# A change to a kernel

A Trainium2 kernel in raw Bass. Each change is traced through the code before it is run; then its result is given, and at the end why.

## The inputs

From the reference program:

~~~python
D_MODEL = 1024
BATCH = 1
SEQ = 512
DEPTH = 2
DEC_BATCH = 1
DEC_SEQ = 32
PAST_LEN = 256
CHUNK = 64
Q_BLOCK = 128
EPS = 1e-6
H_A = 8
A_NOPE = 64
A_ROPE = 32
A_V = 64
Q_LORA = 384
KV_LORA = 256
ROPE_THETA = 10000.0
H_B = 8
D_B = 64
H_C = 8
D_C = 64
H_IDX = 8
D_IDX = 64
TOPK_MAX = 256
NUM_BUCKETS = 32
MAX_DISTANCE = 256
N_BRANCH = 3
MIX_W = 512
D_FF = 2816
IN_SPLITS = (Q_LORA, KV_LORA, A_ROPE,
             H_B * D_B, H_B * D_B, H_B * D_B,
             H_C * D_C, D_C, D_C, H_IDX * D_IDX, D_IDX, H_IDX,
             D_MODEL, D_MODEL, D_MODEL)
IN_OFFSETS = tuple(int(o) for o in np.cumsum(IN_SPLITS)[:-1])
N_IN = int(sum(IN_SPLITS))
kernel_name = 'hybrid_mla_stickbreak_dsa_stream'
_drawn_inputs = setup_inputs
def setup_inputs(seed: int = 0) -> dict:
    key = jax.random.key(seed)
    ks = jax.random.split(key, 24)
    def nrm(k, shape, scale):
        return jax.random.normal(k, shape, jnp.float32) * scale
    def gain(k, shape):
        return 1.0 + 0.02 * jax.random.normal(k, shape, jnp.float32)
    return {
        'x_prompt': nrm(ks[0], (BATCH, SEQ, D_MODEL), 1.0),
        'x_sample': nrm(ks[1], (DEC_BATCH, DEC_SEQ, D_MODEL), 1.0),
        'cache_mla_ckv': nrm(ks[2], (DEPTH, DEC_BATCH, PAST_LEN, KV_LORA), 1.0),
        'cache_mla_krope': nrm(ks[3], (DEPTH, DEC_BATCH, PAST_LEN, A_ROPE), 1.0),
        'cache_sb_k': nrm(ks[4], (DEPTH, DEC_BATCH, PAST_LEN, H_B, D_B), 1.0),
        'cache_sb_v': nrm(ks[5], (DEPTH, DEC_BATCH, PAST_LEN, H_B, D_B), 1.0),
        'cache_dsa_k': nrm(ks[6], (DEPTH, DEC_BATCH, PAST_LEN, D_C), 1.0),
        'cache_dsa_v': nrm(ks[7], (DEPTH, DEC_BATCH, PAST_LEN, D_C), 1.0),
        'cache_dsa_kidx': nrm(ks[8], (DEPTH, DEC_BATCH, PAST_LEN, D_IDX), 1.0),
        'rel_bias': nrm(ks[9], (NUM_BUCKETS, H_C), 0.3),
        'ffn_pre_gain': gain(ks[10], (DEPTH, 2, D_MODEL)),
        'w_ffn_up': nrm(ks[11], (DEPTH, 2, D_MODEL, 2 * D_FF), D_MODEL ** -0.5),
        'w_ffn_down': nrm(ks[12], (DEPTH, 2, D_FF, D_MODEL), D_FF ** -0.5),
        'ffn_post_gain': gain(ks[13], (DEPTH, 2, D_MODEL)),
        'mix_pre_gain': gain(ks[14], (DEPTH, D_MODEL)),
        'w_in': nrm(ks[15], (DEPTH, D_MODEL, N_IN), D_MODEL ** -0.5),
        'mla_q_norm': gain(ks[16], (DEPTH, Q_LORA)),
        'w_mla_uq': nrm(ks[17], (DEPTH, Q_LORA, H_A * (A_NOPE + A_ROPE)), Q_LORA ** -0.5),
        'mla_kv_norm': gain(ks[18], (DEPTH, KV_LORA)),
        'w_mla_ukv': nrm(ks[19], (DEPTH, KV_LORA, H_A * (A_NOPE + A_V)), KV_LORA ** -0.5),
        'w_branch': nrm(ks[20], (DEPTH, N_BRANCH, MIX_W, D_MODEL), MIX_W ** -0.5),
        'w_o': nrm(ks[21], (DEPTH, D_MODEL, D_MODEL), D_MODEL ** -0.5),
        'mix_post_gain': gain(ks[22], (DEPTH, D_MODEL)),
    }
def setup_inputs(seed=0):
    import zlib
    import numpy as np
    out = dict(_drawn_inputs(seed))
    spreads = {}
    factors = {'mla_q_norm': 6.367, 'mla_kv_norm': 2.973}
    for name, (base, spread) in spreads.items():
        noise = np.random.default_rng([zlib.crc32(name.encode()), seed]).standard_normal(out[name].shape)
        drawn = base * np.exp(spread * noise) if base else spread * noise
        out[name] = __import__('jax').numpy.asarray(drawn.astype(out[name].dtype))
    for name, factor in factors.items():
        out[name] = (out[name] * factor).astype(out[name].dtype)
    return out
~~~

## The kernel

This version passes the check below. Parts that the changes do not touch are left out, as marked.

~~~python
import math
from contextlib import ExitStack
import numpy as np
import concourse.bass as bass
from concourse import mybir
F32 = mybir.dt.float32
F32R = mybir.dt.float32r
BF16 = mybir.dt.bfloat16
ALU = mybir.AluOpType
ACT = mybir.ActivationFunctionType
AX_X = mybir.AxisListType.X
P = 128
DEPTH, D, D_FF = 2, 1024, 2816
SEQ, NEW, PAST = 512, 32, 256
TOK = SEQ + NEW
HALF = TOK // 2
# ... lines 17 to 20 left out
H, DH, ROPE = 8, 64, 32
Q_LORA, KV_LORA = 384, 256
MIX = H * DH
KD, KF = D // P, D_FF // P
# ... lines 25 to 30 left out
SCALE_A = (64 + 32) ** -0.5
# ... lines 32 to 36 left out
NSLOT = 4
# ... lines 38 to 41 left out
CH_A, CH_M, CH_B = 0, CH_FFN, CH_FFN + CH_MIX
PC_FFN = 2 * KF + 2 * KD
PC_MIX = 30 + 48 + 8
PC_A, PC_M, PC_B = 0, PC_FFN, PC_FFN + PC_MIX
PC_LAYER = 2 * PC_FFN + PC_MIX
PIECE = 1408
T_FFN = (2 * KF + KD) // 2
T_MIX = 26
T_LAYER = 2 * T_FFN + T_MIX
T_A, T_M, T_B = 0, T_FFN, T_FFN + T_MIX
NORMS = {"pre_a": (0, 0, 8), "post_a": (1, 8, 8), "mix": (2, 16, 8), "q": (3, 24, 3), "kv": (4, 27, 2),
# ... lines 53 to 58 stand in the diff
N_HP = 4
N_BP = N_HP * NBLK
N_BU = N_BP + 3
MASK_AT = [0, 128, 384, 768, 1280]
MASK_W = [128, 256, 384, 512, W_S]
ACC_AT = {1: 1024, 2: 1280, 4: 1664, 3: 2176}
def mixer_tiles():
# ... lines 66 to 74 left out
FILL = [(n, a, b) for n, spans in enumerate(FILLS) for a, b in spans]
TILES = mixer_tiles()
assert len(TILES) == 2 * T_MIX
TILE = {name: i for i, name in enumerate(TILES)}
MIX_CHUNKS = ([("w_in", i, 2048, TILES[2 * i + 1]) for i in range(3)]
# ... lines 80 to 82 left out
              + [("w_mg", 3 * n + b, 1536, m) for m, (b, n) in enumerate(MERGES)]
# ... lines 84 to 89 left out
PIECE_OF = {t: i for i, t in enumerate(TILES[:7])} | {t: 11 + i for i, t in enumerate(TILES[9:28])} | {f"wo{n}": 78 + n for n in range(KD)}
VA_KEYS = [(0, 1), (2, 3), (4, 5), (6,)]
def build(nc, d):
    with ExitStack() as ctx:
# ... lines 94 to 97 left out
        PS = ctx.enter_context(nc.psum_tensor("PS", [P, 8, 512], F32))
        xT = sb("xT", [P, KD, TOK])
# ... lines 100 to 108 left out
        sq = sb("sq", [P, 2, TOK])
        rstd = sb("rstd", [P, TOK])
        eps_c = sb("eps_c", [P, 1])
# ... lines 112 to 115 left out
        sums = sb("sums", [P, 2, 2])
        rinv = sb("rinv", [P, 2, 4])
        ARENA = 35400
        arena_at = nc.sbuf_base
        arena = sb("arena", [P, ARENA])
        ones, neg_ones, neg_tri, ident, sb_mask, chunk_mask = (cst[:, i, :] for i in range(6))
        def region_r(name, at, *shape):
            return nc.alloc_sbuf_tensor_at(name, [P, *shape], F32R, offset=arena_at + 4 * at)
        def region(at, *shape):
            n = int(np.prod(shape))
            v = arena[:, at:at + n]
            if len(shape) == 2:
                v = v.rearrange("p (a b) -> p a b", a=shape[0])
            return v
        act_h = region_r("act_h", 0, KF, TOK)
        act_l = region_r("act_l", KF * TOK, KF, TOK)
        y_f = region(2 * KF * TOK, KD, TOK)
        u_l = region_r("u_l", 2 * KF * TOK, KD, TOK)
        piece_h = region_r("piece_h", (ARENA - 2 * PIECE) // 8 * 8, 2, PIECE)
        gate_s = sq
        piece_m = region_r("piece_m", ARENA - 2048, 2, 1024)
        u_norm_m = region(23448, KD, TOK)
        u_lm = region_r("u_lm", 23448, KD, TOK)
        VB = region(0, 7, 512)
        VC = region(3584, 7, DH)
        kC = region(4032, NKEY)
        qC = region(4832, 4, TOK)
        qB = region(7008, 4, TOK)
        kB = region(9184, 4, NKEY)
        kr = region(12384, NKEY)
        msk = arena[:, 13536:13536 + 784].bitcast(BF16)
        ckv = region(14320, KKV, NKEY)
        qI = region(15920, 4, SEQ + P)
        ql = region(15920, KQ, TOK)
        rope_t = region(17552, TOK)
        kI = region(18480, NKEY)
        wI = region(19280, 5, H)
        x_flat = xT[:].rearrange("p a b -> p (a b)")
        rel = x_flat[:, 0:1024].rearrange("p (a b) -> p a b", a=2)
        rstd_kv = xT[:, 0, :]
        acc = x_flat
        topw, eqv, cum = (x_flat[:, 2688 + 512 * i:3200 + 512 * i] for i in range(3))
        vw_f = region(22296, SEQ + P)
        kr_raw = region(22296, 2, TOK)
        sb_s = region(17552, 2, 1664)
        sb_a = region(20880, 2, 1280)
        sb_s3 = region(28952, 2, 512)
        sb_e = [sq[:, :, 0:512], region(27928, 2, 512)]
        VA = region(0, 7, 512)
        kA = region(9184, 4, NKEY)
        qAr = region(20184, 2, TOK)
        qAn = region(21272, 4, TOK)
        probs = [region(14320, 2, 512), region(30280, 2, 512), region(31304, 2, 512)]
        probT = [region(15344, 2, 512), region(16368, 2, 512)]
        T5 = region(17552, 4, 512)
        T5s = region(19600, 2, W_S)
        topw_tab = region(28288, NREL)
        onehot = region(NREL, NREL)
        relb = region(2 * NREL, H)
        ident_b, sb_mask_b, chunk_mask_b = (
            nc.alloc_sbuf_tensor_at(name, [P, P], BF16, offset=arena_at + 4 * at)
            for name, at in (("ident_b", 13184), ("sb_mask_b", 13312), ("chunk_mask_b", 27800)))
        o_l = [region_r(f"o_l{b}", at, 4, TOK) for b, at in enumerate((21272, 7008, 4832))]
        o_h = [region_r(f"o_h{b}", at, 4, TOK) for b, at in enumerate((11360, 27928, 13536))]
# ... lines 180 to 190 stand in the diff
            "merge_ready", "merge_step", "gate_done", "gate_out", "br_done", "br_out", "x_saved", "x_back", "init_ready", "tab_ps", "tab_sb", "u_norm", "u_high",
            "w_high", "w_low", "half_read", "gate_step", "v_step", "split", "split_c", "vw_turned", "rows_ki", "silu_done", "ropes_in", "masks_ready")}
        done = [sem("tile_done0"), sem("tile_done1")]
        vacated = [sem("tile_vacated0"), sem("tile_vacated1")]
        loaded = [sem(f"slot_loaded{i}") for i in range(NSLOT)]
        blk = ctx.enter_context(nc.Block())
        def alone(eng):
            eng.nop(nofuse=True)
        def unit(u):
            return PS[:, 2 * u:2 * u + 2, :]
        def g_of(l, c):
            return gain[:, l, c:c + 1]
# ... lines 203 to 236 left out
        def _(sp):
            sp.dma_start(xT[:], d["x"]).then_inc(S["x_in"], 16)
# ... lines 239 to 250 left out
            def ffn(l, ab, t0, c0, after):
                w0 = ab * KF
                with sp.Fori(0, 4) as i:
                    for j in range(4):
                        consumed(l, 1, t0 + i * 4 + j)
                        load(one("w_up", l, w0 + i * 4 + j + 4), 2048, c0 + j)
                for f in range(16, KF - 4):
                    consumed(l, 1, t0 + f)
                    load(one("w_up", l, w0 + f + 4), 2048, c0 + f)
# ... lines 260 to 272 left out
            def mixer(l):
                sp.wait_ge(S["xnew"], l * 24 + 16)
                sp.dma_start(d["xs"], xT[:]).then_inc(S["x_saved"], 16)
                for k in range(CH_MIX):
# ... lines 277 to 279 left out
                    else:
                        sp.wait_ge(S["br_done"], l * N_MERGE + by + 1)
                        alone(sp)
                        if by == N_MERGE - 1:
                            sp.wait_ge(S["merge_ready"], l * KD + KD)
                            alone(sp)
                            sp.dma_start(xT[:], d["xs"]).then_inc(S["x_back"], 16)
# ... lines 287 to 296 left out
            sp.dma_start(d["y"], xT[:]).then_inc(S["y_out"], 16)
            sp.wait_ge(S["y_out"], 16)
# ... lines 299 to 302 left out
        def _(pool):
# ... lines 304 to 321 left out
            for l in range(DEPTH):
# ... lines 323 to 328 left out
                def cached(dst, name):
                    pool.dma_start(dst, d[name][bass.ds(l, 1)].rearrange(
                        "l p a b -> p (l a) b" if len(dst.shape) == 3 else "l p a b -> p (l a b)")).then_inc(S["cache_in"], 16)
# ... lines 332 to 364 left out
                pool.dma_start(d["o_kr"][bass.ds(l, 1)].rearrange("l p b -> p (l b)")[:, 0:SEQ], kr[0:ROPE, 0:SEQ]).then_inc(S["rows_out"], 16)
                pool.dma_start(d["o_kr"][bass.ds(l, 1)].rearrange("l p b -> p (l b)")[:, SEQ:TOK], kr[0:ROPE, KEY_NEW:NKEY]).then_inc(S["rows_out"], 16)
# ... lines 367 to 389 left out
                alone(pool)
# ... lines 391 to 401 left out
                for m in range(KD, 2 * KD):
# ... lines 403 to 405 left out
                    if m - KD in (1, 3):
                        h0 = 4 + (m - KD - 1)
                        pool.wait_ge(S["bias_ready"], step_of(l, 1, 4 * ((h0 - 4) // 2) + 3) + 1)
                        alone(pool)
                        for h in (h0, h0 + 1):
# ... lines 411 to 414 left out
                for n, (ch, at, m) in enumerate(OUT_PIECES):
                    low(l, PC_M, 78 + n, (CH_M + ch, n % 2), at, m)
                ffn(l, PC_B, CH_B)
            pool.wait_ge(S["rows_out"], 16 * 12 * DEPTH)
            pool.wait_ge(S["rows_ki"], 16 * 2 * DEPTH)
        @blk.tensor
        def _(pe):
            mm = nc.tensor.matmul
            pe.sem_inc(vacated[0], 2)
            pe.sem_inc(vacated[1], 2)
            pe.sem_inc(S["sq_used"], 2)
            pe.sem_inc(S["root"], 1)
            for n in ("idx_rel", "idx_acc", "probs_ready", "pt_done", "pt_copied", "pv_done", "branch_out"):
# ... lines 428 to 433 left out
            for c in range(2):
                last = mm(PS[0:H, c, 0:320], relb[0:32, :], onehot[0:32, 320 * c:320 * c + 320], start=True, stop=True)
            last.then_inc(S["tab_ps"], 1)
# ... lines 437 to 441 left out
            def open_tile(l, u, turn):
                pe.wait_ge(vacated[u], l * T_LAYER + turn + 2)
            def product(u, steps, n=(0, HALF, TOK), first=True, last=True, m=P):
                ins = None
                for s, (w, x) in enumerate(steps):
                    for b in range(2):
                        ins = mm(PS[0:m, 2 * u + b, 0:n[b + 1] - n[b]], w, x[:, n[b]:n[b + 1]],
# ... lines 449 to 454 stand in the diff
                    pe.wait_ge(S["root"], l * N_NORM + j + 1)
# ... lines 456 to 461 stand in the diff
                ins.then_inc(S["sq_used"], 1)
            def sum_partitions(l, norm):
# ... lines 464 to 475 stand in the diff
                for k in range(K):
                    w = buf[:, hs, k * P:(k + 1) * P]
                    for n, x in enumerate((x_h, x_l)):
                        for b in range(2):
                            mm(PS[:, 2 * u + b, 0:HALF], w, x[k][:, HALF * b:HALF * b + HALF],
                               start=first and k == 0 and n == 0, stop=False)
                pe.wait_ge(S["w_low"], piece + 1)
                for k in range(K):
                    for b in range(2):
# ... lines 485 to 491 stand in the diff
                            before(k)
                        pe.wait_ge(S["hready"], l * 24 + h0 + k + 1)
                        for g in range(2):
                            if k == 0:
                                pe.wait_ge(S["w_high"], piece + g + 1)
                            for n, x in enumerate((x_h, x_l)):
# ... lines 498 to 503 stand in the diff
                            if q == 0:
                                pe.wait_ge(S["w_low"], piece + g + 1)
                            for b in range(2):
                                ins = mm(PS[:, 2 * g + b, 0:HALF], w_l[g][:, q * P:(q + 1) * P], x_h[q][:, HALF * b:HALF * b + HALF],
                                         start=False, stop=q == KD - 1)
                            if q == KD - 1:
                                ins.then_inc(done[g], 1)
            def ffn(l, t0, c0, p0, pre, post, h0):
                u_h, u_lo = [uT_r[:, k, 0:TOK] for k in range(KD)], [u_l[:, k, :] for k in range(KD)]
                def up(f, ch):
                    for g in range(2):
                        open_tile(l, g, t0 + f)
                        split_product(l, g, l * PC_LAYER + p0 + f * 2 + g, g, ring_r[:, ch % NSLOT, g * 1024:g * 1024 + 1024],
                                      u_h, u_lo, buf=piece_h)
# ... lines 518 to 524 stand in the diff
                        up(i * 4 + j + 1, c0 + j + 1)
                up(KF - 1, c0 + KF - 1)
                pe.wait_ge(vacated[1], l * T_LAYER + t0 + 11 + 2)
                def down(u, turn, n, ch):
                    open_tile(l, u, turn)
                    for kh in range(2):
                        if kh and u == 0:
                            pe.wait_ge(vacated[1], l * T_LAYER + t0 + KF + 2)
                        split_product(l, u, l * PC_LAYER + p0 + 2 * KF + n * 2 + kh, kh, ring_r[:, (ch + kh) % NSLOT, :],
                                      [act_h[:, 11 * kh + k, :] for k in range(11)], [act_l[:, 11 * kh + k, :] for k in range(11)],
                                      first=kh == 0, last=kh == 1, buf=piece_h)
                alone(pe)
                with pe.Fori(0, 2) as i:
                    for j in range(4):
                        down(j % 2, t0 + KF + j // 2 + i * 2, i * 4 + j, c0 + KF + 2 * j)
                sum_partitions(l, post)
# ... lines 541 to 546 stand in the diff
                    t = TILE[name]
                    open_tile(l, t % 2, T_M + t // 2)
                    product(t % 2, steps, **kw)
                def split_tile(name, x_h, x_l, chunk_of, at):
                    t, piece = TILE[name], PIECE_OF[name]
                    open_tile(l, t % 2, T_M + t // 2)
                    split_product(l, t % 2, l * PC_LAYER + PC_M + piece, piece % 2, ring_r[:, (ch + chunk_of) % NSLOT, at:at + 1024],
                                  x_h, x_l)
                for g in range(2):
                    open_tile(l, g, T_M)
                first_pair(l, l * PC_LAYER + PC_M, [ring_r[:, ch % NSLOT, g * 1024:g * 1024 + 1024] for g in range(2)], u_h, u_lo, 8,
# ... lines 558 to 567 left out
                for i in range(4):
                    piece = 7 + i
                    slot, at, _ = IN_PIECES[piece]
                    w_h, w_l = piece_m[:, piece % 2, :], ring_r[:, (ch + slot) % NSLOT, at:at + 1024]
                    pe.wait_ge(S["w_low"], l * PC_LAYER + PC_M + piece + 1)
                    for s in range(5):
                        for kk in range(2):
                            k, n = 2 * i + kk, slice(512 * kk, 512 * kk + 512)
                            for m, (x, w) in enumerate(((uT_r, w_h), (u_lm, w_h), (uT_r, w_l))):
                                ins = mm(PS[:, banks[s], :], tokens(x, k, s), w[:, n], start=k == 0 and m == 0, stop=k == KD - 1 and m == 2)
# ... lines 578 to 580 left out
                    if i == 0:
                        pe.wait_ge(vacated[TILE["vw"] % 2], l * T_LAYER + turn_of("vw") + 3)
                        alone(pe)
# ... lines 584 to 586 left out
                pe.wait_ge(S["cache_in"], (l * N_CACHE + N_CACHE) * 16)
                for name in ("v0", "v1"):
                    pe.wait_ge(vacated[TILE[name] % 2], l * T_LAYER + turn_of(name) + 3)
                for p in range(16):
                    s, h = 1 + p // 4, 2 * (p % 4)
                    k0, w = keys(s)
                    pe.wait_ge(S["idx_rel"], l * 32 + 2 * p + 2)
                    for e in range(2):
                        mm(PS[:, 6 + e, 0:w], qI[64 * e:64 * e + 64, h // 2, P * s:P * s + P], kI[64 * e:64 * e + 64, k0:k0 + w],
                           start=True, stop=True).then_inc(S["idx_done"], 1)
                    tile_span(l, f"qC{p // 4}", u_h, u_lo, IN_PIECES[11 + p // 4], 12 * (p % 4), 12 * (p % 4) + 12)
                for i in range(15, 30):
                    name = TILES[9 + i - 11]
                    split_tile(name, u_h, u_lo, IN_PIECES[i][0], IN_PIECES[i][1])
                    if name in ("ql1", "ql2", "kv0"):
                        square_sum(l, "q", ("ql1", "ql2", "kv0").index(name))
                    if name in ("qB0", "qB1"):
                        square_sum(l, "kv", ("qB0", "qB1").index(name))
# ... lines 605 to 647 left out
            def tile_span(l, name, x_h, x_l, at, a, e):
                t, piece = TILE[name], l * PC_LAYER + PC_M + PIECE_OF[name]
                u, hs = t % 2, PIECE_OF[name] % 2
                w_l = ring_r[:, (CH_M + at[0]) % NSLOT, at[1]:at[1] + 1024]
                if a == 0:
                    pe.wait_ge(vacated[u], l * T_LAYER + T_M + t // 2 + 2)
                    pe.wait_ge(S["w_high"], piece + 1)
                for j in range(a, e):
                    if j == 4 * KD:
                        pe.wait_ge(S["w_low"], piece + 1)
# ... lines 658 to 667 left out
            def merge_span(l, m, u, a, e):
                b = MERGES[m][0]
                piece = l * PC_LAYER + PC_M + 30 + 2 * m
                w_l = ring_r[:, (CH_M + 20 + m) % NSLOT, :]
                for i in range(a, e):
                    gate = i < 48
                    j, K = (i, KD) if gate else (i - 48, 4)
                    x_h, x_l = (uT_r, u_lm) if gate else (o_h[b], o_l[b])
                    hs = 0 if gate else 1
                    half = slice(HALF * (j % 2), HALF * (j % 2) + HALF)
                    if j == 0:
                        pe.wait_ge(S["w_high"], piece + hs + 1)
# ... lines 680 to 684 left out
                    if j == 4 * K:
                        pe.wait_ge(S["w_low"], piece + hs + 1)
# ... lines 687 to 695 left out
            def branch_b(l):
                nb, npv = l * N_BU, l * (N_BP + 1)
                rows = (NEW, P, P)
                def scores(u):
                    bank = pair_bank(u)
# ... lines 701 to 724 left out
                def cumulate(u):
                    bank = pair_bank(u)
# ... lines 727 to 736 left out
                    else:
                        m = rows[u - N_BP]
                        alone(pe)
                        for e in range(2):
                            for v in range(N_BP, u):
                                m2 = rows[v - N_BP]
                                mm(PS[0:m, bank + e, 0:P], neg_ones[0:m2, 0:m], soft_plus(v)[0:m2, e, :], start=False, stop=False,
                                   skip_group_check=True)
                            ins = mm(PS[0:m, bank + e, 0:P], neg_tri[0:m, 0:m], soft_plus(u)[0:m, e, :], start=False, stop=True,
                                     skip_group_check=True)
# ... lines 747 to 758 left out
                pe.wait_ge(S["root"], l * N_NORM + NORMS["kv"][0] + 2)
# ... lines 760 to 781 left out
            def attend(l, c):
                V = (VA, VC)[c]
                def scores(q):
# ... lines 785 to 790 left out
                    if s < 4:
# ... lines 792 to 795 left out
                        else:
                            for e in range(2):
                                r = 64 * e
                                mm(PS[:, e, 0:w], qAn[r:r + 64, p, qs], kA[r:r + 64, p, 0:w], start=True, stop=False,
                                   skip_group_check=True)
                            for e in range(2):
                                h = 2 * p + e
                                r4 = 32 * (h % 4)
                                mm(PS[:, e, 0:w], qAr[r4:r4 + 32, h // 4, qs], kr[r4:r4 + 32, 0:w], start=False, stop=False,
                                   skip_group_check=True)
# ... lines 806 to 810 left out
                    for e in range(2):
                        for j in range(4):
# ... lines 813 to 815 left out
                            if c == 0:
                                mm(out, qAn[r:r + 64, h // 2, SEQ:TOK], kA[r:r + 64, h // 2, k0:k0 + w], start=True, stop=False,
                                   skip_group_check=True)
# ... lines 819 to 826 left out
                def transposes(q):
# ... lines 828 to 830 left out
                    alone(pe)
# ... lines 832 to 835 left out
                def values(q):
# ... lines 837 to 841 left out
                    if s == 4:
                        alone(pe)
                    tiles = key_tiles(s)
                    for hp in range(1 if s < 4 else 4):
                        for t, (_, m, at, vt) in enumerate(tiles):
                            for e in range(2):
# ... lines 848 to 854 left out
                                ins = mm(PS[DH * e:DH * e + DH, 4 + g % 2, cols], V[0:m, vt, hv:hv + DH], pt,
                                         start=t == 0, stop=t == len(tiles) - 1, skip_group_check=True)
# ... lines 857 to 876 left out
            for l in range(DEPTH):
                ffn(l, T_A, CH_A, PC_A, "pre_a", "post_a", 0)
                mixer(l)
                ffn(l, T_B, CH_B, PC_B, "pre_b", "post_b", 16)
        N_ACT = 70
        @blk.scalar
        def _(act):
            A = nc.scalar.activation
# ... lines 885 to 887 left out
            A(topw_tab[0:H, :].rearrange("p (a b) -> p a b", a=2), PS[0:H, 0:2, 0:320], ACT.Copy).then_inc(S["tab_sb"], 1)
            act.wait_ge(S["init_ready"], 1)
            def square(l, norm, k, src, scale=1.0):
                act.wait_ge(S["sq_used"], l * N_SQ + NORMS[norm][1] + k + 1)
                b = (k + (norm == "kv")) % 2
                A(sq[:, b, :] if len(src.shape) == 2 else sq[:, b, :].rearrange("p (a b) -> p a b", a=2),
                  src, ACT.Square, scale=scale).then_inc(S["sq_ready"], 1)
# ... lines 895 to 900 stand in the diff
                for k in range(KD):
                    act.wait_ge(S["xnew"], l * 24 + v * 8 + k + 1)
                    square(l, norm, k, xT[:, k, :])
                root(l, norm)
            def filled(l, u, turn):
                act.wait_ge(done[u], l * T_LAYER + turn + 1)
            def high_input(l, u):
                for k in range(KD):
                    act.wait_ge(S["u_norm"], l * KD + k + 1)
                    A(uT_r[:, k, :], u[:, k, :], ACT.Copy).then_inc(S["u_high"], 1)
            def high(ch, i, hs, at, n, l, buf=piece_m):
                act.wait_ge(loaded[ch % NSLOT], (l * (CH_LAYER // NSLOT) + ch // NSLOT + i + 1) * 16)
                A(buf[:, hs, 0:n], ring[:, ch % NSLOT, at:at + n], ACT.Copy).then_inc(S["w_high"], 1)
            def ffn(l, t0, c0, pre, post, v):
                high(c0, 0, 0, 0, 1024, l, piece_h)
                high(c0, 0, 1, 1024, 1024, l, piece_h)
                q = l * 2 + v // 2
                c = NORMS[pre][1]
                if l == 0 and v == 0:
                    act.wait_ge(S["gain_in"], 16)
                for k in range(KD):
                    act.wait_ge(S["xnew"], l * 24 + v * 8 + k + 1)
                    A(uT_r[:, k, 0:TOK], xT[:, k, :], ACT.Copy, scale=g_of(l, c + k)).then_inc(S["u_high"], 1)
# ... lines 924 to 929 stand in the diff
                with act.Fori(0, 5) as i:
                    for j in range(4):
                        filled(l, 0, t0 + i * 4 + j)
                        high(c0 + j + 1, i, 0, 0, 1024, l, piece_h)
                        silu(i * 4 + j, j)
                        filled(l, 1, t0 + i * 4 + j)
                        high(c0 + j + 1, i, 1, 1024, 1024, l, piece_h)
                for f in (KF - 2, KF - 1):
                    filled(l, 0, t0 + f)
                    if f == KF - 2:
                        high(c0 + KF - 1, 0, 0, 0, 1024, l, piece_h)
                    else:
                        high(c0 + KF, 0, 0, 0, PIECE, l, piece_h)
                    silu(f, f)
                    filled(l, 1, t0 + f)
                    if f == KF - 2:
                        high(c0 + KF - 1, 0, 1, 1024, 1024, l, piece_h)
                    else:
                        high(c0 + KF + 1, 0, 1, 0, PIECE, l, piece_h)
                act.preload_act_table_set("sqrt_and_others")
                for n in range(KD):
                    u = n % 2
                    if n < KD - 1:
                        act.wait_ge(S["half_read"], q * KD + n + 1)
                        high(c0 + KF + 2 * n + 2, 0, 0, 0, PIECE, l, piece_h)
                    filled(l, u, t0 + KF + n // 2)
                    if n < KD - 1:
                        high(c0 + KF + 2 * n + 3, 0, 1, 0, PIECE, l, piece_h)
                    square(l, post, n, unit(u)[:, :, 0:HALF])
                    A(y_f[:, n, :].rearrange("p (a b) -> p a b", a=2), unit(u)[:, :, 0:HALF], ACT.Copy).then_inc(vacated[u], 1)
                root(l, post)
            def mixer(l):
# ... lines 962 to 970 left out
                pre_norm(l, "mix", 1)
# ... lines 972 to 981 left out
                def to_keys(name, dst, at_hand=False):
                    u = unit_of(name) if at_hand else evac(name)
                    A(dst[:, 0:HALF], PS[:, 2 * u, 0:HALF], ACT.Copy)
                    A(dst[:, HALF:SEQ], PS[:, 2 * u + 1, 0:SEQ - HALF], ACT.Copy)
                    A(dst[:, KEY_NEW:NKEY], PS[:, 2 * u + 1, SEQ - HALF:HALF], ACT.Copy).then_inc(vacated[u], 1)
                def to_queries(name, dst, scale=1.0, at_hand=False):
                    u = unit_of(name) if at_hand else evac(name)
                    A(dst.rearrange("p (a b) -> p a b", a=2), unit(u)[:, :, 0:HALF], ACT.Copy, scale=scale).then_inc(vacated[u], 1)
                to_keys("kI", kI)
                def to_blocks(name, dst):
                    u = evac(name)
                    A(dst[:, 0:HALF], PS[:, 2 * u, 0:HALF], ACT.Copy)
                    A(dst[:, HALF:SEQ], PS[:, 2 * u + 1, 0:SEQ - HALF], ACT.Copy)
                    A(dst[:, SEQ:SEQ + P].rearrange("p (a b) -> p a b", a=4),
                      PS[:, 2 * u + 1, SEQ - HALF:HALF].unsqueeze(1).broadcast_to([P, 4, NEW]), ACT.Copy).then_inc(vacated[u], 1)
# ... lines 997 to 1011 left out
                for n in range(2):
# ... lines 1013 to 1016 left out
                    A(VB[:, 2 * n:2 * n + 2, :], unit(u), ACT.Copy).then_inc(vacated[u], 1)
                act.wait_ge(S["x_saved"], 16 * (l + 1))
                i = 0
                for s in range(1, 5):
                    _, w = keys(s)
                    for h in range(H):
                        act.wait_ge(S["idx_done"], l * 32 + i + 1)
                        act.wait_ge(S["idx_acc"], l * 32 + i + 1)
                        A(rel[:, i % 2, 0:w], PS[:, 6 + i % 2, 0:w], ACT.Relu, scale=SCALE_I).then_inc(S["idx_rel"], 1)
# ... lines 1026 to 1038 left out
                for i in range(4):
                    to_queries(f"qB{i}", qB[:, i, :], scale=DH ** -0.5)
                    if i == 2:
                        act.wait_ge(S["idx_acc"], l * 32 + 34)
# ... lines 1043 to 1047 left out
                act.wait_ge(S["rows_out"], 16 * (l * 12 + 12))
                for i in range(4):
                    to_queries(f"uq{i}", qAn[:, i, :])
                    if i == 0:
                        act.wait_ge(S["sb_pv"], l * (N_BP + 1) + N_BP + 2)
                        A(qB[:, :, SEQ:TOK], PS[:, 4, 0:P].rearrange("p (a b) -> p a b", a=4), ACT.Copy).then_inc(S["sb_out"], 1)
                for i in range(4):
                    u = evac(f"kA{i}")
                    A(kA[:, i, :].rearrange("p (a b) -> p a b", a=2), unit(u)[:, :, 0:NKEY // 2], ACT.Copy).then_inc(vacated[u], 1)
                for i, kts in enumerate(VA_KEYS):
                    u = evac(f"vA{i}")
                    if len(kts) == 2:
                        A(VA[:, kts[0]:kts[0] + 2, :], unit(u), ACT.Copy).then_inc(vacated[u], 1)
                    else:
                        m = P if kts[0] < 6 else NEW
                        A(VA[0:m, kts[0], :], PS[0:m, 2 * u, :], ACT.Copy).then_inc(vacated[u], 1)
# ... lines 1064 to 1076 left out
            def gate(l, m):
# ... lines 1078 to 1080 left out
                A(gate_t.rearrange("p (a b) -> p a b", a=2), unit(u)[:, :, 0:HALF], ACT.Tanh, scale=0.5).then_inc(S["gate_out"], 1)
# ... lines 1082 to 1091 left out
            def branch_b(l):
# ... lines 1093 to 1098 left out
                def soft(u):
# ... lines 1100 to 1104 left out
                    A(e, PS[0:m, pair_bank(u):pair_bank(u) + 2, 0:w], ACT.Abs).then_inc(S["act_step"], 1)
                    act.wait_ge(S["act_step"], st + 2 * u + 1)
                    A(e, e, ACT.Exp, scale=-1.0).then_inc(S["act_step"], 1)
                    act.wait_ge(S["act_step"], st + 2 * u + 2)
                    A(e, e, ACT.Ln, bias=1.0).then_inc(S["sb_soft"], 1)
                def weights(u):
# ... lines 1111 to 1114 left out
                    A(stick_weights(u)[0:m], PS[0:m, pair_bank(u):pair_bank(u) + 2, 0:w], ACT.Exp).then_inc(S["sb_a_ready"], 1)
                def out_pair(p):
                    act.wait_ge(S["sb_pv"], npv + 4 * p + 5)
                    A(qB[:, p, 0:SEQ], PS[:, 4 + p % 2, :], ACT.Copy).then_inc(S["sb_out"], 1)
# ... lines 1119 to 1125 left out
            def attend(l, c):
                dst = (qAn, qC)[c]
                def softmax(q):
# ... lines 1129 to 1133 left out
                    for e in range(2):
                        ins = A(x[:, e, 0:w], PS[:, e, 0:w] if c == 0 else x[:, e, 0:w], ACT.Exp,
                                scale=SCALE_A if c == 0 else 1.0, bias=nbias[:, b, e:e + 1], accum_out=sums[:, b, e:e + 1])
                    ins.then_inc(S["probs_ready"], 1)
                def normalise(q):
# ... lines 1139 to 1141 left out
                    for e in range(2):
                        ins = A(probs[n % 3][:, e, 0:w], probs[n % 3][:, e, 0:w], ACT.Copy, scale=rinv[:, b, e:e + 1])
                    ins.then_inc(S["norm_ready"], 1)
                def out_pair(p):
                    g = 5 * (2 * l + c) + p
                    act.wait_ge(S["pv_done"], step_of(l, c, min(4 * p + 3, N_STEP - 1)) + 3)
                    if p < 4:
                        A(dst[:, p, 0:SEQ], PS[:, 4 + g % 2, :], ACT.Copy).then_inc(S["branch_out"], 1)
                    else:
                        A(dst[:, :, SEQ:TOK], PS[:, 4 + g % 2, 0:P].rearrange("p (a b) -> p a b", a=4),
                          ACT.Copy).then_inc(S["branch_out"], 1)
# ... lines 1153 to 1158 left out
                for i in range(N_STEP + 3):
# ... lines 1160 to 1164 left out
                    if c == 1 and 2 <= i < N_STEP + 2:
                        copy_probs(act, lambda o, x: A(o, x, ACT.Copy), l, c, i - 2)
# ... lines 1167 to 1173 left out
            for l in range(DEPTH):
                ffn(l, T_A, CH_A, "pre_a", "post_a", 0)
                mixer(l)
                ffn(l, T_B, CH_B, "pre_b", "post_b", 2)
        N_DVE = [None]
        @blk.vector
        def _(dve):
            V = nc.vector
            V.memset(eps_c[:], EPS).then_inc(S["init_ready"], 1)
            dve.wait_ge(S["x_in"], 16)
            dve.sem_inc(S["xnew"], 8)
            dve.wait_ge(S["gain_in"], 16)
            dve.wait_ge(S["consts_in"], 16)
            per = DVE_STEPS
            count = [0]
            def link(l, ins):
                count[0] += 1
# ... lines 1191 to 1210 stand in the diff
            def split_input(l, pre, n_y, k):
                dve.wait_ge(S["u_high"], (l * 3 + n_y) * KD + k + 1)
                V.scalar_tensor_tensor(out=u_l[:, k, :], in0=xT[:, k, :], scalar=g_of(l, NORMS[pre][1] + k),
                                       in1=uT_r[:, k, 0:TOK].bitcast(F32), op0=ALU.mult, op1=ALU.subtract).then_inc(S["hready"], 1)
            def post_norm(l, norm, y, half, n_y, then=None):
                c0 = NORMS[norm][1]
                for k in range(KD - 1):
                    dve.wait_ge(S["sq_ready"], l * N_SQ + c0 + k + 1)
                    if k:
# ... lines 1220 to 1229 stand in the diff
                        dve.wait_ge(S["x_back"], 16 * (l + 1))
                    V.scalar_tensor_tensor(out=xT[:, k, :], in0=y[:, k, :], scalar=0.5 if half else 1.0, in1=xT[:, k, :],
                                           op0=ALU.mult, op1=ALU.add).then_inc(S["xnew"], 1)
                scale(0)
                scale(1)
                add(0)
                add(1)
# ... lines 1237 to 1239 left out
                for k in range(2, KD):
                    scale(k)
                    if then:
                        dve.wait_ge(S["xnew"], 8 + l * 24 + n_y * 8 + k)
                        then(k - 1)
                    add(k)
                if then:
                    dve.wait_ge(S["xnew"], 8 + l * 24 + n_y * 8 + KD)
                    then(KD - 1)
            def filled(l, u, turn):
# ... lines 1250 to 1257 stand in the diff
                    dve.wait_ge(vacated[1], l * T_LAYER + t0 + f + 1)
                    V.tensor_tensor(halves(g), unit(0)[:, :, 0:HALF], halves(rstd[:]), ALU.mult).then_inc(vacated[0], 1)
                    dve.wait_ge(S["silu_done"], q * KF + f + 1)
                    V.tensor_tensor(g, g, rstd[:], ALU.mult).then_inc(S["gate_step"], 1)
                    hi = act_h[:, bass.ds(f, 1)].rearrange("p o n -> p (o n)")
                    lo = act_l[:, bass.ds(f, 1)].rearrange("p o n -> p (o n)")
                    filled(l, 1, t0 + f)
                    dve.wait_ge(S["gate_step"], q * 3 * KF + f * 3 + 1)
                    V.tensor_tensor(halves(hi), halves(g), up, ALU.mult).then_inc(S["gate_step"], 1)
                    V.tensor_tensor(halves(g), halves(g), up, ALU.mult).then_inc(S["gate_step"], 1)
                    dve.wait_ge(S["gate_step"], q * 3 * KF + f * 3 + 3)
                    V.tensor_tensor(lo, g, hi.bitcast(F32), ALU.subtract).then_inc(vacated[1], 1)
                alone(dve)
# ... lines 1271 to 1274 left out
            def mixer(l):
                pre_norm(l, "mix", 1, u_norm_m, u_lm)
# ... lines 1277 to 1279 left out
                for s in range(1, 5):
                    w = MASK_W[s]
                    a = acc[:, ACC_AT[s]:ACC_AT[s] + w]
                    for h in range(H):
                        dve.wait_ge(S["idx_rel"], l * 32 + i + 3)
                        if h == 0:
                            V.tensor_scalar(a, rel[:, i % 2, 0:w], wI[:, s, h:h + 1], None, ALU.mult).then_inc(S["idx_acc"], 1)
                        else:
                            dve.wait_ge(S["idx_acc"], l * 32 + i + 2)
                            V.scalar_tensor_tensor(out=a, in0=rel[:, i % 2, 0:w], scalar=wI[:, s, h:h + 1], in1=a, op0=ALU.mult,
                                                   op1=ALU.add).then_inc(S["idx_acc"], 1)
                        i += 1
                dve.wait_ge(S["idx_acc"], l * 32 + 34)
# ... lines 1293 to 1301 left out
                invert(l, "q")
                for k in range(KQ):
                    V.scalar_tensor_tensor(out=ql[:, k, :], in0=ql[:, k, :], scalar=g_of(l, 24 + k), in1=rstd[:],
                                           op0=ALU.mult, op1=ALU.mult).then_inc(S["lat_ready"], 1)
                invert(l, "kv", rstd_kv)
                for k in range(KKV):
                    for a, b, c in ((0, SEQ, 0), (KEY_NEW, NKEY, SEQ)):
                        V.scalar_tensor_tensor(out=ckv[:, k, a:b], in0=ckv[:, k, a:b], scalar=g_of(l, 27 + k),
                                               in1=rstd_kv[:, c:c + b - a], op0=ALU.mult, op1=ALU.mult).then_inc(S["lat_ready"], 1)
# ... lines 1311 to 1314 left out
                dve.wait_ge(S["rows_out"], 16 * (l * 12 + 12))
                for g in range(2):
                    a2 = lambda v: v.rearrange("p (a b) -> p a b", a=2)
                    for e, (name, dst) in enumerate(((f"qr{g}", qAr[:, g, :]), (f"qs{g}", rope_t))):
                        u = TILE[name] % 2
                        filled(l, u, turn_of(name))
                        V.tensor_tensor(a2(dst), unit(u)[:, :, 0:HALF], a2(ropes[:, e, :]), ALU.mult).then_inc(vacated[u], 1)
# ... lines 1322 to 1334 left out
            def merge(l, m):
                halves = lambda v: v.rearrange("p (a b) -> p a b", a=2)
# ... lines 1337 to 1341 left out
                V.scalar_tensor_tensor(out=halves(merged[:, n, :] if ph == 0 else mt), in0=halves(gate_t), scalar=1.0,
                                       in1=unit(3 if ph < 2 else 1)[:, :, 0:HALF], op0=ALU.add, op1=ALU.mult).then_inc(S["br_out"], 1)
# ... lines 1344 to 1365 left out
            def select_last(l, s, n):
# ... lines 1367 to 1376 left out
                V.tensor_scalar(msk[:, MASK_AT[s]:MASK_AT[s] + w], wk, -1.0, BIG, ALU.add, ALU.mult).then_inc(S["sel_ready"], 1)
                dve.wait_ge(S["sel_ready"], l * 4 + n)
                alone(dve)
            def rotate_keys(l):
# ... lines 1381 to 1384 left out
                V.tensor_tensor(rope_t, kr_raw[:, 0, :], ropes[:, 0, :], ALU.mult).then_inc(S["rope_step"], 1)
# ... lines 1386 to 1389 left out
            def branch_b(l):
# ... lines 1391 to 1395 left out
                for u in range(N_BU):
# ... lines 1397 to 1402 left out
                    if u < N_BP and u % 4 in (1, 2):
                        before = sb_s[:, :, 0:256] if u % 4 == 1 else sb_s[:, :, 896:1280]
# ... lines 1405 to 1408 left out
                        V.tensor_tensor(later_keys(u % 4 + 1), soft_plus(u), before, ALU.add).then_inc(S["sb_later"], 1)
# ... lines 1410 to 1412 left out
            def attend(l, c):
# ... lines 1414 to 1417 left out
                def bias(q):
# ... lines 1419 to 1440 left out
                    V.tensor_scalar(nbias[:, b, :], mx[:, b, :], -SCALE_A if c == 0 else -1.0, None, ALU.mult).then_inc(S["bias_ready"], 1)
# ... lines 1442 to 1470 left out
def shape_constants():
# ... lines 1472 to 1482 left out
    half = ROPE // 2
    inv = np.float32(10000.0) ** (-np.arange(half, dtype=np.float32) / np.float32(half))
# ... lines 1485 to 1494 left out
    at = np.concatenate([[0], np.cumsum([384, 256, 32, 512, 512, 512, 512, 64, 64, 512, 64, 8, 1024, 1024, 1024])])
# ... lines 1496 to 1576 left out
~~~

## The check

Each version is built for the chip and then run in the instruction-level simulator with its race detector on. The run must end, and the outputs must be finite and agree with the reference within bounds. A version can fail by a data race, a semaphore race, a deadlock, NaN or inf, wrong values, a read of memory that it has not written, or a refusal by the build. The simulator fills memory that was never written with NaN and refuses most reads of bytes that still belong to an earlier tile.

## Change 1, to the kernel above

~~~diff
--- before.py
+++ after.py
@@ -53,6 +53,8 @@
          "mix_post": (5, 29, 8), "pre_b": (6, 37, 8), "post_b": (7, 45, 8)}
 N_NORM, N_SQ = 8, 53
 LAG = 5
+QUARTER = TOK // 4
+SPREAD = {n: i for i, n in enumerate(("pre_a", "post_a", "mix", "mix_post", "pre_b", "post_b"))}
 STEPS = [(p, s) for p in range(4) for s in range(NBLK)] + [(4, 4)]
 N_STEP = len(STEPS)
 N_PAIR = 10
@@ -180,11 +182,12 @@
         merged_l = region_r("merged_l", 0, KD, TOK)
         merged_h = region_r("merged_h", 15712, KD, TOK)
         y_m = region(4832, KD, TOK)
+        root_q = region(30112, QUARTER)
         gate_t, mt = sq[:, 1, :], rstd[:]
         merged = xT
         S = {n: sem(n) for n in (
             "consts_in", "x_in", "gain_in", "table_out", "table_in", "xnew", "hready", "sq_ready", "sq_used",
-            "root", "inv", "yscaled", "cache_in", "rows_out", "y_out", "idx_done", "idx_rel", "idx_acc",
+            "root", "inv", "spread", "rstd_in", "yscaled", "cache_in", "rows_out", "y_out", "idx_done", "idx_rel", "idx_acc",
             "sel_ready", "lat_ready", "rope_step", "qr_ready", "dve_step", "act_step", "sb_done", "sb_soft",
             "sb_sp_ready", "sb_cum", "sb_later", "sb_a_ready", "sb_pv", "sb_out", "s_done", "bias_ready", "probs_ready",
             "pt_done", "pt_copied", "pv_done", "rinv_ready", "norm_ready", "branch_out", "t5_in01", "t5_in2", "t5_in3", "t5s_in",
@@ -449,6 +452,17 @@
                                  start=first and s == 0, stop=last and s == len(steps) - 1)
                 if last:
                     ins.then_inc(done[u], 1)
+            def sum_quarters(x, first, last):
+                for j in range(4):
+                    ins = mm(PS[32 * j:32 * j + 32, 4, 0:QUARTER], ones[:, 0:32], x[:, QUARTER * j:QUARTER * j + QUARTER],
+                             start=first, stop=last, skip_group_check=True)
+                return ins
+            def spread(l, norm):
+                pe.wait_ge(S["inv"], l * N_NORM + NORMS[norm][0] + 1)
+                for j in (0, 2, 1, 3):
+                    ins = mm(PS[:, 6 + j // 2, QUARTER * (j % 2):QUARTER * (j % 2) + QUARTER], ones[32 * j:32 * j + 1, :],
+                             root_q[32 * j:32 * j + 1, :], start=j % 2 == 0, stop=True, skip_group_check=True)
+                ins.then_inc(S["spread"], 1)
             def square_sum(l, norm, k):
                 j, q0, K = NORMS[norm]
                 if k == 0 and norm != "kv":
@@ -456,6 +470,9 @@
                 pe.wait_ge(S["sq_ready"], l * N_SQ + q0 + k + 1)
                 if norm == "kv" and k == 0:
                     pe.wait_ge(S["idx_rel"], l * 32 + 34)
+                if norm in SPREAD:
+                    sum_quarters(sq[:, k % 2, :], k == 0, k == K - 1).then_inc(S["sq_used"], 1)
+                    return
                 for b in range(2):
                     ins = mm(PS[:, (6 if norm == "kv" else 4) + b, 0:HALF], ones, sq[:, (k + (norm == "kv")) % 2, HALF * b:HALF * b + HALF],
                              start=k == 0, stop=k == K - 1)
@@ -464,12 +481,10 @@
                 j, q0, K = NORMS[norm]
                 pe.wait_ge(S["root"], l * N_NORM + j + 1)
                 pe.wait_ge(S["sq_used"], l * N_SQ + q0 + K + 1)
-                for b in range(2):
-                    mm(PS[:, 4 + b, 0:HALF], ones, rstd[:, HALF * b:HALF * b + HALF], start=True, stop=False)
+                sum_quarters(rstd, True, False)
                 pe.wait_ge(S["sq_ready"], l * N_SQ + q0 + K)
-                for b in range(2):
-                    ins = mm(PS[:, 4 + b, 0:HALF], ones, sq[:, (K - 1) % 2, HALF * b:HALF * b + HALF], start=False, stop=True)
-                ins.then_inc(S["sq_used"], 1)
+                sum_quarters(sq[:, (K - 1) % 2, :], False, True).then_inc(S["sq_used"], 1)
+                spread(l, norm)
             def split_product(l, u, piece, hs, w_l, x_h, x_l, first=True, last=True, buf=piece_m):
                 K = len(x_h)
                 pe.wait_ge(S["w_high"], piece + 1)
@@ -485,7 +500,7 @@
                         ins = mm(PS[:, 2 * u + b, 0:HALF], w_l[:, k * P:(k + 1) * P], x_h[k][:, HALF * b:HALF * b + HALF],
                                  start=False, stop=last and k == K - 1)
                 ins.then_inc(done[u] if last else S["half_read"], 1)
-            def first_pair(l, piece, w_l, x_h, x_l, h0, buf, before=None):
+            def first_pair(l, piece, w_l, x_h, x_l, h0, buf, before=None, spread_at_end=None):
                 for k in range(KD + LAG):
                     if k < KD:
                         if before:
@@ -498,6 +513,8 @@
                                 for b in range(2):
                                     mm(PS[:, 2 * g + b, 0:HALF], buf[:, g, k * P:(k + 1) * P], x[k][:, HALF * b:HALF * b + HALF],
                                        start=k == 0 and n == 0, stop=False)
+                    if k == KD + LAG - 2 and spread_at_end:
+                        spread(l, spread_at_end)
                     if k >= LAG:
                         q = k - LAG
                         for g in range(2):
@@ -518,7 +535,7 @@
                 for g in range(2):
                     open_tile(l, g, t0)
                 first_pair(l, l * PC_LAYER + p0, [ring_r[:, c0 % NSLOT, g * 1024:g * 1024 + 1024] for g in range(2)], u_h, u_lo, h0,
-                           piece_h, lambda k: square_sum(l, pre, k))
+                           piece_h, lambda k: square_sum(l, pre, k), pre)
                 alone(pe)
                 with pe.Fori(0, 5) as i:
                     for j in range(4):
@@ -541,6 +558,7 @@
             def mixer(l):
                 for k in range(KD):
                     square_sum(l, "mix", k)
+                spread(l, "mix")
                 ch = CH_M
                 u_h, u_lo = [uT_r[:, k, :] for k in range(KD)], [u_lm[:, k, :] for k in range(KD)]
                 def tile(name, steps, **kw):
@@ -895,6 +913,9 @@
             def root(l, norm, dst=rstd[:], bank=4):
                 j, q0, K = NORMS[norm]
                 act.wait_ge(S["sq_used"], l * N_SQ + q0 + K + 2)
+                if norm in SPREAD:
+                    A(root_q, PS[:, 4, 0:QUARTER], ACT.Sqrt, scale=1.0 / (K * P), bias=eps_c[:]).then_inc(S["root"], 1)
+                    return
                 A(dst.rearrange("p (a b) -> p a b", a=2), PS[:, bank:bank + 2, 0:HALF], ACT.Sqrt, scale=1.0 / (K * P),
                   bias=eps_c[:]).then_inc(S["root"], 1)
             def pre_norm(l, norm, v):
@@ -924,6 +945,8 @@
                     square(l, pre, k, xT[:, k, :])
                 root(l, pre)
                 act.preload_act_table_set("silu_and_others")
+                act.wait_ge(S["spread"], l * len(SPREAD) + SPREAD[pre] + 1)
+                A(rstd[:].rearrange("p (a b) -> p a b", a=2), unit(3)[:, :, 0:HALF], ACT.Copy).then_inc(S["rstd_in"], 1)
                 def silu(f, j):
                     act.wait_ge(vacated[0], l * T_LAYER + t0 + f + 3)
                     A(gate_s[:, j % 2, :], gate_s[:, j % 2, :], ACT.Silu).then_inc(S["silu_done"], 1)
@@ -1191,20 +1214,24 @@
                 ins.then_inc(S["dve_step"], 1)
                 dve.wait_ge(S["dve_step"], l * per + count[0])
                 alone(dve)
+            halves = lambda v: v.rearrange("p (a b) -> p a b", a=2)
             def invert(l, norm, r=rstd[:]):
                 j = NORMS[norm][0]
                 dve.wait_ge(S["root"], l * N_NORM + j + 2)
                 V.reciprocal(r, r).then_inc(S["inv"], 1)
                 dve.wait_ge(S["inv"], l * N_NORM + j + 1)
+            def rstd_of(l, norm):
+                invert(l, norm, root_q)
+                dve.wait_ge(S["spread"], l * len(SPREAD) + SPREAD[norm] + 1)
             def pre_norm(l, norm, v, u_f, u_lo):
-                invert(l, norm)
+                rstd_of(l, norm)
                 c0 = NORMS[norm][1]
                 def rest(k):
                     dve.wait_ge(S["u_high"], (l * 3 + v) * KD + k + 1)
                     V.tensor_tensor(u_lo[:, k, 0:TOK], u_f[:, k, 0:TOK], uT_r[:, k, 0:TOK].bitcast(F32), ALU.subtract).then_inc(S["hready"], 1)
                 for k in range(KD):
-                    V.scalar_tensor_tensor(out=u_f[:, k, 0:TOK], in0=xT[:, k, :], scalar=g_of(l, c0 + k), in1=rstd[:],
-                                           op0=ALU.mult, op1=ALU.mult).then_inc(S["u_norm"], 1)
+                    V.scalar_tensor_tensor(out=halves(u_f[:, k, 0:TOK]), in0=halves(xT[:, k, :]), scalar=g_of(l, c0 + k),
+                                           in1=unit(3)[:, :, 0:HALF], op0=ALU.mult, op1=ALU.mult).then_inc(S["u_norm"], 1)
                     if k:
                         rest(k - 1)
                 rest(KD - 1)
@@ -1220,10 +1247,10 @@
                         dve.wait_ge(S["sq_used"], l * N_SQ + c0 + k + 2)
                     ins = V.tensor_tensor(rstd[:], rstd[:], sq[:, k % 2, :], ALU.add) if k else V.tensor_copy(rstd[:], sq[:, 0, :])
                     ins.then_inc(S["sq_used"], 1)
-                invert(l, norm)
+                rstd_of(l, norm)
                 def scale(k):
-                    V.scalar_tensor_tensor(out=y[:, k, :], in0=y[:, k, :], scalar=g_of(l, c0 + k), in1=rstd[:],
-                                           op0=ALU.mult, op1=ALU.mult).then_inc(S["yscaled"], 1)
+                    V.scalar_tensor_tensor(out=halves(y[:, k, :]), in0=halves(y[:, k, :]), scalar=g_of(l, c0 + k),
+                                           in1=unit(3)[:, :, 0:HALF], op0=ALU.mult, op1=ALU.mult).then_inc(S["yscaled"], 1)
                 def add(k):
                     dve.wait_ge(S["yscaled"], l * 24 + n_y * 8 + k + 1)
                     if norm == "mix_post" and k == 0:
@@ -1250,8 +1277,8 @@
                 dve.wait_ge(done[u], l * T_LAYER + turn + 1)
             def ffn(l, t0, pre, post, n_y, then):
                 q = l * 2 + n_y // 2
-                invert(l, pre)
-                halves = lambda v: v.rearrange("p (a b) -> p a b", a=2)
+                invert(l, pre, root_q)
+                dve.wait_ge(S["rstd_in"], q + 1)
                 def gated(f, j):
                     g, up = gate_s[:, j, :], unit(1)[:, :, 0:HALF]
                     filled(l, 0, t0 + f)
~~~

### Trace

1. The hunks, in order.
- `QUARTER` = 544 // 4 = 136; `SPREAD` numbers six norms 0 to 5.
- `root_q = region(30112, QUARTER)`: arena floats 30112 to 30247.
- New semaphores `spread` and `rstd_in`.
- PE `sum_quarters` writes bank 4, columns 0:136, four partition groups; PE `spread` reads `root_q` and writes banks 6 and 7.
- `square_sum` and `sum_partitions` use `sum_quarters`; the latter ends in `spread`.
- `first_pair` calls `spread` at k = 11; `ffn` passes `pre`; the mixer calls `spread(l, "mix")`.
- ACT `root` writes `root_q`; ACT `ffn` copies `unit(3)` into `rstd`.
- DVE inverts `root_q`; `pre_norm` and `scale` read `unit(3)`; `ffn` waits on `rstd_in`.

2. Does `root_q` overlap live data? With TOK = 544: `y_f` and `u_l` span 23936 to 28287. `o_h2`'s list gives `o_h[1]` at 27928 with 2176 floats, ending at 30103. `probs[1]` starts at 30280. `sb_s3` ends at 29975, `sb_e[1]` at 28951. `piece_h` starts at 32584, `piece_m` at 33352. `topw_tab` starts at 28288 with length `NREL`, whose line is left out; the copy into it has 2 × 320 = 640 columns, reaching 28927. Among printed regions, 30112 to 30247 is a gap. ACT `root` writes all 128 partitions × 136 columns before the DVE read, which waits `root >= l*8 + j + 2`.

3. Values of `sum_quarters`. For j = 0..3, `ones[:, 0:32]` is [128, 32] and `x` is [128, 136]; the output is partitions 32j to 32j+31, starting at 0, 32, 64, 96. The Trainium skill, page "PSUM — Partial Sum Buffer", states that a first matmul clears the written-bits of the bank only on the quadrants it writes, so the four groups do not disturb each other. At k = 0 each overwrites, at k = 1..7 each adds. Quadrant j then holds the sums for tokens 136j to 136j+135, and the scale 1/(8 × 128) matches D = 1024.

4. Values of `spread`. Order j = 0, 2, 1, 3 gives: bank 6 columns 0:136 (start), bank 7 columns 0:136 (start), bank 6 columns 136:272, bank 7 columns 136:272 (no start). The start clears the bits of the whole bank on all four quadrants, so the later two overwrite. Bank 6 holds tokens 0 to 271 and bank 7 tokens 272 to 543, which is the layout of `halves`. `ones[32j:32j+1, :]` and `root_q[32j:32j+1, :]` start at the same partition, 0, 64, 32, 96, all permitted tile positions.

5. Do two row tiles write one bank together? j = 0 is row tile 0 into bank 6; j = 1 is row tile 32 into bank 6, all 128 output partitions in both. j = 2 (row 64) and j = 3 (row 96) share bank 7 likewise. No wait stands between the four `mm` calls; only the last has `then_inc`. The Trainium skill, page "PSUM — Partial Sum Buffer", says different row tiles cannot access one bank at the same time, that software must synchronise them, and that a collision was measured at four or more columns. The page "TensorE: Matmul & The Clock Gate" says matmuls start and end in program order, but that those in distinct row groups run concurrently, starting about 4 ns apart. One matmul into the other bank, itself in another row group, lies between j = 0 and j = 1; it shifts the start by a few ns against 136 columns of streaming. So the bank 6 pair and the bank 7 pair overlap. This is a bank conflict at the first `spread`, layer 0, `pre_a`.

6. A test against the unchanged code. In `attend`, `scores` writes bank e from `qAn[r:r+64]` and then from `qAr[r4:r4+32]`. For p = 0, e = 1: rows 64 to 127 into bank 1, then rows 0 to 31 into bank 0, then rows 32 to 63 into bank 1, with no printed wait. Those are 64-row and 32-row tiles, two tiling modes, while the measured collision is for row tiles of one mode. The four `spread` matmuls all have one row and 128 columns, one mode. That passage therefore does not clear step 5. Whether the check accepts one interleaved matmul as separation, the Trainium skill does not say.

7. Semaphore counts. `spread` rises in the order pre_a, post_a, mix, mix_post, pre_b, post_b, provided `sum_partitions` is called for mix_post in the omitted lines; six per layer. ACT waits 1 and 5 in layer 0, 7 and 11 in layer 1. `rstd_in` rises once per `ffn`; q = 0, 1, 2, 3 wait 1, 2, 3, 4. `inv` still rises eight times per layer; PE waits j + 1. `sq_used` still gets one increment per `square_sum` and one per `sum_partitions`. All agree.

8. Deadlock in `first_pair`? `spread` at k = 11 needs `inv`, which needs `root`, which needs `sq_used` from `square_sum` at k = 7, already issued. In the mixer, DVE's `rstd_of` is the first thing `pre_norm` does, and PE's `spread` precedes the wait on `hready`. No cycle forms.

9. Banks 6 and 7, earlier readers before each `spread`. For post_a: ACT's copy of the pre_a values precedes `gated` through `rstd_in`. For mix: DVE `scale` reads feed `yscaled`, then `add`, then `xnew`, then ACT squares, `root`, `inv`. For pre_b the same chain holds. For mix_post, `merge` reads `unit(3 if ph < 2 else 1)` on DVE, and SP's `merge_ready` wait suggests these finish before the output tiles; the deciding lines are left out.

10. Later writers of banks 6 and 7. After mix, the index matmuls follow `first_pair`, which waits `hready` for k = 7; `rest(7)` waits `u_high`, which follows `u_norm` of the last `unit(3)` read. That orders them. In `post_norm`, `then` work touches SBUF only; ACT's copy in the next `ffn` waits on the next `spread`, after all `scale` reads by step 9.

11. The new write to `rstd`. ACT's copy follows `spread`, hence `inv`, hence DVE's earlier accumulation and PE's `sum_quarters(rstd, ...)`. `mt` aliases `rstd` in the merge, finished before mix_post. Each DVE instruction has one PSUM input; `y` and `xT` are SBUF. `root_q` is rewritten only after squares that depend on the previous `spread`. Bank 4 is reopened after the `root` wait at k = 0.

12. Weighing. Values, counts and cross-engine order close. The open fault is step 5: two row tiles writing bank 6, and two writing bank 7, with no semaphore, met on every schedule in the first `spread`. The interleaved order leaves a real chance that the check accepts it. The forecast is a PSUM bank conflict reported as a race.

Verdict before the run: it fails with a data race (chance of passing: 42 in 100).

### Result

The version failed with a data race.

~~~text
PsumBankConflict: PSUM bank conflict (core 0): PE WRITE(PS) and the earlier PE WRITE(PS) both use PSUM bank 6, partitions 0-31, and nothing orders them: the earlier instruction is PE instruction #123 and engine PE is only synchronized with PE instructions through #98. PSUM collision: two Tensor Engine matmuls from different row tiles (stationary operands at SBUF partitions 0 and 32, tiling mode 32x128) write the same PSUM bank quadrant (partitions 0-127 and 0-127) without ordering. The PE array runs different row tiles of one tiling mode concurrently; on trn2 this is NRT error 1004 (PSUM_COLLISION) at 4 or more fp32 columns per matmul and silently wrong sums at 1-2 columns.
Prior Instruction I-1776 :  PE Matmult wait:S[inv]>=1 out=[dt.float32@PS_set+3072:[[4096, 128], [1, 136]]] in=[dt.float32@arena_set+30112:[[35400, 1], [1, 136]], dt.float32@cst_set:[[768, 1], [1, 128]]] start_tensor_calc=True stop_tensor_calc=True tile_size=(32, 128) tile_position=(0, 0) 
Current Instruction I-1778 :  PE Matmult out=[dt.float32@PS_set+3208:[[4096, 128], [1, 136]]] in=[dt.float32@arena_set+1162912:[[35400, 1], [1, 136]], dt.float32@cst_set+24576:[[768, 1], [1, 128]]] start_tensor_calc=False stop_tensor_calc=True tile_size=(32, 128) tile_position=(32, 0) 
~~~

## Trying a fix

Step 5 found this: PE instruction #123 is `j = 0` at PS offset 3072, row tile 0, and I-1778 is `j = 1` at 3208, row tile 32, both bank 6. A repair must make PE wait for the first pair; bank 7 needs it too.

~~~diff
--- before.py
+++ after.py
@@ -188,5 +188,5 @@
         S = {n: sem(n) for n in (
             "consts_in", "x_in", "gain_in", "table_out", "table_in", "xnew", "hready", "sq_ready", "sq_used",
-            "root", "inv", "spread", "rstd_in", "yscaled", "cache_in", "rows_out", "y_out", "idx_done", "idx_rel", "idx_acc",
+            "root", "inv", "spread", "spread_half", "rstd_in", "yscaled", "cache_in", "rows_out", "y_out", "idx_done", "idx_rel", "idx_acc",
             "sel_ready", "lat_ready", "rope_step", "qr_ready", "dve_step", "act_step", "sb_done", "sb_soft",
             "sb_sp_ready", "sb_cum", "sb_later", "sb_a_ready", "sb_pv", "sb_out", "s_done", "bias_ready", "probs_ready",
@@ -461,6 +461,10 @@
                 pe.wait_ge(S["inv"], l * N_NORM + NORMS[norm][0] + 1)
                 for j in (0, 2, 1, 3):
+                    if j == 1:
+                        pe.wait_ge(S["spread_half"], l * len(SPREAD) + SPREAD[norm] + 1)
                     ins = mm(PS[:, 6 + j // 2, QUARTER * (j % 2):QUARTER * (j % 2) + QUARTER], ones[32 * j:32 * j + 1, :],
                              root_q[32 * j:32 * j + 1, :], start=j % 2 == 0, stop=True, skip_group_check=True)
+                    if j == 2:
+                        ins.then_inc(S["spread_half"], 1)
                 ins.then_inc(S["spread"], 1)
             def square_sum(l, norm, k):
~~~

The increment on `j = 2` covers `j = 0` as well, because matmuls complete in order, so the wait before `j = 1` orders both bank pairs. `spread_half` rises once per `spread` call, six per layer, and depends on nothing issued after the wait, so no deadlock follows. The remaining risk is a fault in the left-out merge or attention lines that the early stop hid; the printed orderings make a pass likely. Chance of passing: 80 in 100.

The patched version passed the check.

The run confirms the forecast: the wait on `spread_half` before `j = 1` cures the fault in both banks; the patched version was not run on a chip. It gives up the overlap of the first pair with the second, and the four pieces stay. "A repair must make PE wait" is too narrow: pieces from one row tile would need no wait. "six per layer" rests on a left-out `mix_post` call.

## Why change 1 failed

The rule is in the Trainium skill, page "PSUM — Partial Sum Buffer": two TensorE writes from different row tiles of one tiling mode must not meet in one bank and quadrant, and software has to order them. Before the change, `ones` entered the printed norm sums with all 128 partitions, so they had a single row tile and queue order was enough. A chip would meet the fault too: that page records error 1004 at four or more columns.

The trace in hindsight. The verdict was right, and step 5 decided it. The result settles the doubt of steps 6 and 12: one interleaved matmul into the other bank is not accepted as separation. The bank 7 pair of step 5 was not reported, as the run stopped at bank 6; the patched version orders it with the same wait. Step 2 rested on a left-out line for `NREL`, steps 7 and 9 on left-out lines for the mix_post call and the merge's readers. The patched version leaves those parts unchanged, so the check accepts them.

To carry over. When a change splits a matmul into pieces whose stationary operands start at different 32-partition groups, list the PSUM bank and quadrants of each piece. Where two row tiles of one tiling mode write one bank quadrant, there must be between them a wait that shows the earlier complete or an explicit drain; reordering them around a matmul to another bank does not separate them.
